# A change to a kernel

A Trainium2 kernel in raw Bass. Each change is traced through the code before it is run; then its result is given, and at the end why.

## The inputs

From the reference program:

~~~python
D_MODEL = 1024
BATCH = 1
SEQ = 2048
DEPTH = 1
DEC_BATCH = 1
DEC_SEQ = 32
PAST_LEN = 4096
CHUNK = 64
Q_BLOCK = 128
D_MIX = D_MODEL
RET_HEADS = 4
RET_DK = D_MIX // 2 // RET_HEADS
RET_DV = RET_DK
RET_WIDTH = RET_HEADS * RET_DV
DIFF_HEADS = 4
DIFF_DV = (D_MIX - RET_WIDTH) // DIFF_HEADS
DIFF_DK = DIFF_DV // 2
DIFF_WIDTH = DIFF_HEADS * DIFF_DV
IN_WIDTHS = (RET_HEADS * RET_DK, RET_HEADS * RET_DK, RET_WIDTH, RET_WIDTH,
             2 * DIFF_HEADS * DIFF_DK, 2 * DIFF_HEADS * DIFF_DK, DIFF_WIDTH)
D_IN = sum(IN_WIDTHS)
D_FF = 4 * D_MODEL
ROPE_THETA = 10000.0
NORM_EPS = 1e-6
SUBLN_EPS = 1e-5
NEG_INF = -1e30
kernel_name = 'hybrid_retention_diffattn_stream_step'
_drawn_inputs = setup_inputs
def setup_inputs(seed: int = 0) -> dict:
    key = jax.random.key(seed)
    ks = jax.random.split(key, 20)
    f32 = jnp.float32
    def gain(k, n):
        return 1.0 + 0.02 * jax.random.normal(k, (DEPTH, n), f32)
    return {
        'x_prompt': jax.random.normal(ks[0], (BATCH, SEQ, D_MODEL), f32),
        'x_sample': jax.random.normal(ks[1], (DEC_BATCH, DEC_SEQ, D_MODEL), f32),
        'cache_diff_k': jax.random.normal(ks[2], (DEPTH, DEC_BATCH, PAST_LEN, 2 * DIFF_HEADS, DIFF_DK), f32),
        'cache_diff_v': jax.random.normal(ks[3], (DEPTH, DEC_BATCH, PAST_LEN, DIFF_HEADS, DIFF_DV), f32),
        'state_ret': 0.5 * jax.random.normal(ks[4], (DEPTH, DEC_BATCH, RET_HEADS, RET_DK, RET_DV), f32),
        'norm_mix_pre': gain(ks[5], D_MODEL),
        'norm_mix_post': gain(ks[6], D_MODEL),
        'w_in': jax.random.normal(ks[7], (DEPTH, D_MODEL, D_IN), f32) * D_MODEL ** -0.5,
        'diff_subln': gain(ks[8], DIFF_DV),
        'lambda_q1': 0.1 * jax.random.normal(ks[9], (DEPTH, DIFF_DK), f32),
        'lambda_k1': 0.1 * jax.random.normal(ks[10], (DEPTH, DIFF_DK), f32),
        'lambda_q2': 0.1 * jax.random.normal(ks[11], (DEPTH, DIFF_DK), f32),
        'lambda_k2': 0.1 * jax.random.normal(ks[12], (DEPTH, DIFF_DK), f32),
        'w_out': jax.random.normal(ks[13], (DEPTH, D_MIX, D_MODEL), f32) * D_MIX ** -0.5,
        'norm_ffn_pre': gain(ks[14], D_MODEL),
        'norm_ffn_post': gain(ks[15], D_MODEL),
        'w_up': jax.random.normal(ks[16], (DEPTH, D_MODEL, D_FF), f32) * D_MODEL ** -0.5,
        'w_down': jax.random.normal(ks[17], (DEPTH, D_FF, D_MODEL), f32) * D_FF ** -0.5,
    }
def setup_inputs(seed=0):
    import zlib
    import numpy as np
    out = dict(_drawn_inputs(seed))
    spreads = {}
    factors = {'norm_mix_post': 3.687,
     'diff_subln': 4.524,
     'lambda_q1': 6.06,
     'lambda_k1': 8.0,
     'norm_ffn_pre': 13.34,
     'norm_ffn_post': 51.794,
     'lambda_q2': 8.0,
     'lambda_k2': 22.197}
    for name, (base, spread) in spreads.items():
        noise = np.random.default_rng([zlib.crc32(name.encode()), seed]).standard_normal(out[name].shape)
        drawn = base * np.exp(spread * noise) if base else spread * noise
        out[name] = __import__('jax').numpy.asarray(drawn.astype(out[name].dtype))
    for name, factor in factors.items():
        out[name] = (out[name] * factor).astype(out[name].dtype)
    return out
~~~

## The kernel

This version passes the check below. Parts that the changes do not touch are left out, as marked.

~~~python
import concourse.bass as bass
from concourse import mybir
from contextlib import ExitStack, contextmanager
import itertools
F32 = mybir.dt.float32
F32R = mybir.dt.float32r
BF16 = mybir.dt.bfloat16
ALU = mybir.AluOpType
ACT = mybir.ActivationFunctionType
AX = mybir.AxisListType
P = 128
CHUNK = 64
# ... lines 13 to 22 left out
def phase(nc):
    before = nc.snapshot_sems()
    with ExitStack() as ctx:
        yield ctx
# ... lines 27 to 37 left out
class Prep:
    def __init__(self, nc, ctx, tag, banks, d_model, rows, junk=None, in_place=False, depth=2):
        def sb(name, shape, dt=F32):
            return ctx.enter_context(nc.sbuf_tensor(f"{tag}_{name}", shape, dt))
# ... lines 42 to 65 left out
    def load(self, sp, src, u, t1=None, rows=P):
        if t1 is not None:
            sp.wait_ge(self.s_xT, t1 - 2)
        sp.dma_start(self.x[u][0:rows, :], src).then_inc(self.s_x[u], 16)
# ... lines 70 to 96 left out
    def act_hi(self, act, u, t1, n=P, pair=0):
        act.wait_ge(self.s_xT, t1)
        for b in range(2):
            self.nc.scalar.activation(self.hi[u][:, 4 * b:4 * b + 4, :], self.view(2 * pair + b, n),
                                      ACT.Copy).then_inc(self.s_hi, 1)
    def dve_lo(self, dve, u, t1, n=P, pair=0):
        for b in range(2):
            dve.wait_ge(self.s_hi, 2 * t1 - 1 + b)
            self.nc.vector.tensor_tensor(out=self.lo[u][:, 4 * b:4 * b + 4, :], in0=self.view(2 * pair + b, n),
                                         in1=self.hi[u][:, 4 * b:4 * b + 4, :].bitcast(F32),
                                         op=ALU.subtract).then_inc(self.s_lo, 1)
class Weights:
    def __init__(self, nc, ctx, tag, chunks, kt, staged=True, inner=None, like=None):
# ... lines 110 to 124 left out
        else:
            home = [inner if inner and c == chunks - 1 else ctx for c in range(chunks)]
            both = [[sb(f"w{n}{c}", [P, kt, N], F32R, home[c]) for n in ("hi", "lo")] for c in range(chunks)]
            self.hi, self.lo = zip(*both)
        self.pieces = [(c, k) for c in range(chunks) for k in range(0, kt, self.deep)]
# ... lines 130 to 132 left out
    def some(self, only):
        return list(enumerate(self.pieces))[only or slice(None)]
    def load(self, sp, w_kpn, col0, only=None):
        b = len(self.stage)
        for i, (c, k) in self.some(only):
            if i >= b:
                sp.wait_ge(self.s_lo, i - b + 1)
            sp.dma_start(self.stage[i % b], w_kpn[k:k + self.deep, :, col0 + c * N:col0 + (c + 1) * N]
                         .rearrange("k p n -> p k n")).then_inc(self.s_raw[i % b], 16)
    def act_hi(self, act, only=None):
        b = len(self.stage)
        for i, (c, k) in self.some(only):
            act.wait_ge(self.s_raw[i % b], 16 * (i // b + 1))
            self.nc.scalar.activation(self.hi[c][:, k:k + self.deep, :], self.stage[i % b],
                                      ACT.Copy).then_inc(self.s_hi, 1)
    def dve_lo(self, dve, only=None):
        b = len(self.stage)
        for i, (c, k) in self.some(only):
            dve.wait_ge(self.s_hi, i + 1)
            self.nc.vector.tensor_tensor(out=self.lo[c][:, k:k + self.deep, :], in0=self.stage[i % b],
                                         in1=self.hi[c][:, k:k + self.deep, :].bitcast(F32),
                                         op=ALU.subtract).then_inc(self.s_lo, 1)
# ... lines 155 to 174 left out
def retention_stage(nc, hold, ctx, banks, keep, shared, seq, dec, x_p, x_s, gain, w_in, rope_tab, ret_tab, ident_d, state_in,
                    ret_scratch, rows_scratch, state_p, state_s):
    nt = seq // P
    ntile = nt + 1
    def sb(name, shape, dt=F32):
        return ctx.enter_context(nc.sbuf_tensor(f"ret_{name}", shape, dt))
# ... lines 181 to 183 left out
    me = Stage()
    rope_a, rope_b = shared.rope_a, shared.rope_b
    wt = Weights(nc, hold, "retw", 4, 8, inner=ctx)
# ... lines 187 to 202 left out
    s_z = sem("z_ready")
    s_ropeq = sem("rope_terms")
    s_qk = sem("qk_rotated")
# ... lines 206 to 215 left out
    s_osc = sem("o_scaled")
# ... lines 217 to 224 left out
    wv = w_in.rearrange("(k p) n -> k p n", p=P)
# ... lines 226 to 228 left out
    def sync(sp):
        pre.load(sp, xv[0], 0)
# ... lines 231 to 233 left out
        wt.load(sp, wv, 0, slice(0, 4))
        sp.dma_start(rope[0][:], rv[0][:, 0:192]).then_inc(s_rope[0], 16)
        pre.load(sp, xv[1], 1)
        wt.load(sp, wv, 0, slice(4, 8))
        wt.load(sp, wv, 0, slice(8, 12))
        sp.dma_start(decay[:], ret_tab[:, 0:4 * P]).then_inc(s_decay, 16)
        wt.load(sp, wv, 0, slice(12, 16))
# ... lines 241 to 246 left out
        def store_rows(t):
            sp.wait_ge(pre.s_lo, 2 * t + 2)
            for i, part in enumerate((pre.hi[0], pre.lo[0])):
                sp.dma_start(rows_scratch[i, t], part[:].rearrange("p k n -> p (k n)").bitcast(F32)).then_inc(s_rows, 16)
        def ahead(t, n, u):
            store_rows(t)
            pre.load(sp, xv[t + 2], u, t + 3)
            sp.wait_ge(s_ropeq, 2 * t + 2)
            sp.dma_start(rope[u][:], rv[t + 2][:, 0:192]).then_inc(s_rope[u], 16)
            store(t + 1, n, u)
        tiles(sp, nt // 2 - 1, ahead)
# ... lines 258 to 265 stand in the diff
        yield "last whole tile stored"
        store(nt + 1, 0, 0)
        sp.wait_ge(s_S, nt + 2)
        sp.dma_start(state_p.rearrange("h d v -> d h v"),
                     state[0][:].rearrange("d (h v) -> d h v", h=4)).then_inc(s_fin, 16)
        sp.dma_start(state_s.rearrange("h d v -> d h v"),
                     state[1][:].rearrange("d (h v) -> d h v", h=4)).then_inc(s_fin, 16)
        yield "everything stored"
        sp.wait_ge(s_fin, 32)
        sp.wait_ge(s_rows, 32 * nt)
        sp.wait_ge(s_out[0], 16 * (nt // 2 + 2))
        sp.wait_ge(s_out[1], 16 * (nt // 2 + 1))
    def gpsimd(pool):
# ... lines 279 to 285 left out
        def body(t, n, u, dec_tile=False):
# ... lines 287 to 289 left out
            for i, dst in enumerate((qn, kn)):
                pool.wait_ge(s_ropeq, 2 * t + 1 + i)
                nc.gpsimd.tensor_tensor(out=dst[:], in0=rope_a[i][:], in1=rope_b[i][:],
                                        op=ALU.add).then_inc(s_qk, 1)
            pool.wait_ge(s_qk, 2 * t + 2)
# ... lines 295 to 304 left out
    def scalar(act, next_weights):
        pre.act_meansq(act, 0, 1, 1)
        pre.act_hi(act, 0, 1)
        wt.act_hi(act, slice(0, 8))
        pre.act_meansq(act, 1, 1, 2)
        wt.act_hi(act, slice(8, 16))
        def body(t, n, u, last=False, first=False):
            if not last:
                t2, n2, u2 = following(t, n, u)
                if not first:
                    pre.act_meansq(act, u2, n2, t2 + 1)
            act.wait_ge(s_z, 4 * t + 3)
            nc.scalar.activation(vn[:], Z[0][:], ACT.Copy).then_inc(s_v, 1)
            act.wait_ge(s_qkT, t + 1)
# ... lines 319 to 327 stand in the diff
            act.wait_ge(s_osc, t + 1)
            for h in range(4):
                nc.scalar.activation(pre.junk[:, h * P:(h + 1) * P], osc[:, h * P:(h + 1) * P], ACT.Square,
                                     accum_out=ssr[:, h:h + 1]).then_inc(s_ssr, 1)
            act.wait_ge(s_ssr, 4 * t + 4)
            nc.scalar.activation(msr[:], ssr[:], ACT.Copy, scale=1.0 / HD, bias=NORM_EPS).then_inc(s_msr, 1)
        body(0, 1, 0, first=True)
        body(1, 1, 1)
        tiles(act, nt // 2, body, 1)
        body(nt, nt // 2 + 1, 0, True)
    def vector(dve, next_weights):
# ... lines 339 to 341 left out
        pre.dve_lo(dve, 0, 1)
        wt.dve_lo(dve, slice(0, 8))
        def body(t, n, u, dec_tile=False, first=False):
# ... lines 345 to 351 left out
            for i in range(2):
                dve.wait_ge(s_z, 4 * t + 1 + i)
                z, zs = rope_views(Z[i][:], 4, 64)
                cos = rope[u][:, 0:64].unsqueeze(1).to_broadcast([P, 8, 64])
                sin = rope[u][:, 64:192].rearrange("p (a d) -> p a d", a=2).unsqueeze(1)\
                    .to_broadcast([P, 4, 2, 64])
                nc.vector.tensor_tensor(out=rope_a[i][:].rearrange("p (h d) -> p h d", d=64),
                                        in0=Z[i][:].rearrange("p (h d) -> p h d", d=64), in1=cos,
                                        op=ALU.mult)
                nc.vector.tensor_tensor(out=rope_b[i][:].rearrange("p (h a d) -> p h a d", a=2, d=64),
                                        in0=zs, in1=sin, op=ALU.mult).then_inc(s_ropeq, 1)
# ... lines 363 to 369 stand in the diff
                dve.wait_ge(s_decay, 16)
            dve.wait_ge(s_sc, t + 1)
            nc.vector.tensor_tensor(out=aT[:], in0=SC[:], in1=decay[:],
# ... lines 373 to 378 stand in the diff
                                    in1=small[:, 0:4].unsqueeze(2).to_broadcast([P, 4, P]),
                                    op=ALU.mult).then_inc(s_osc, 1)
            dve.wait_ge(s_st, t + 1)
            for h in range(4):
                hs = slice(h * P, (h + 1) * P)
                last = nc.vector.scalar_tensor_tensor(out=S[:, hs], in0=S[:, hs],
                                                      scalar=float(log2[h] ** length), in1=QT[:, hs],
                                                      op0=ALU.mult, op1=ALU.add)
            last.then_inc(s_S, 1)
# ... lines 388 to 390 left out
            for h in range(4):
                hs = slice(h * P, (h + 1) * P)
# ... lines 393 to 401 left out
    def tensor(pe):
        pe.wait_ge(s_ident, 16)
        pre.pe_transpose(pe, ident[:], 1)
        def body(t, n, u, dec_tile=False, first=False):
            S = state[1 if dec_tile else 0]
            pe.wait_ge(pre.s_lo, 2 * t + 2)
            wt.project(pe, 0, pre.hi[0], pre.lo[0], Z[0][:], first).then_inc(s_z, 1)
            wt.project(pe, 1, pre.hi[0], pre.lo[0], Z[1][:], first).then_inc(s_z, 1)
            pe.wait_ge(s_ropeq, 2 * t + 1)
            wt.project(pe, 2, pre.hi[0], pre.lo[0], Z[0][:], first).then_inc(s_z, 1)
            pe.wait_ge(s_qk, 2 * t + 2)
# ... lines 413 to 418 left out
            wt.project(pe, 3, pre.hi[0], pre.lo[0], Z[1][:], first).then_inc(s_z, 1)
# ... lines 420 to 429 left out
            for h in range(4):
                hs = slice(h * P, (h + 1) * P)
# ... lines 432 to 435 left out
            for h in range(4):
                hs = slice(h * P, (h + 1) * P)
# ... lines 438 to 446 left out
    me.sync, me.gpsimd, me.scalar, me.vector, me.tensor = sync, gpsimd, scalar, vector, tensor
    me.wt, me.s_z, me.s_xn, me.s_rows, me.s_v, me.s_g, me.s_osc = wt, s_z, pre.s_xn, s_rows, s_v, s_g, s_osc
    return me
def diff_projection_stage(nc, ctx, banks, keep, shared, before_it, seq, past, dec, rows_scratch, w_in, rope_tab, q_scratch,
                          k_p, v_p, k_s, v_s, cache_k, cache_v, subln, lambdas, mixd_scratch):
    nt = seq // P
# ... lines 453 to 458 left out
    def sb(name, shape, dt=F32):
        return ctx.enter_context(nc.sbuf_tensor(f"dp_{name}", shape, dt))
    def sem(name):
        return nc.alloc_semaphore(f"dp_{name}")
    me = Stage()
# ... lines 464 to 466 left out
    wt = Weights(nc, ctx, "dpw", 3, 8, like=before_it.wt)
# ... lines 468 to 470 left out
    Sall = sb("S", [P, 2 * keys])
# ... lines 472 to 476 left out
    KTc, AT, vlate = wt.raw, wt.raw[0], wt.raw[1]
# ... lines 478 to 487 left out
    s_z = sem("z_ready")
    s_ropeq = sem("rope_terms")
    s_qk = sem("qk_rotated")
# ... lines 491 to 503 left out
    wv = w_in.rearrange("(k p) n -> k p n", p=P)
# ... lines 505 to 529 left out
    def sync(sp, earlier):
# ... lines 531 to 550 left out
                sp.wait_ge(d_av, g - 1)
            for i in tiles_of(g):
                sp.dma_start(vst[i % 8][0:key_rows(i), :], vs if i == D - 1 else cvv[i])\
                    .then_inc(d_v[i % 8], 16)
        next(earlier)
        sp.wait_ge(before_it.wt.s_lo, len(before_it.wt.pieces))
        wt.load(sp, wv, 2048, slice(0, 4))
        load_rope(0)
        load_rope(1)
        for i, row in enumerate(lambdas):
# ... lines 561 to 569 stand in the diff
        for j in jobs:
            u, n = ring(j)
            m = rows(j)
            for s in range(3):
                if j:
                    slot = slot_of(j, s)
                    load_keys(slot + 2)
                    if A0 - 4 <= slot < A0 - 4 + 2 * nch and slot % 2 == A0 % 2:
                        load_values((slot - A0 + 4) // 2)
                if s == 2 and j + 2 <= nt:
                    load_rope(j + 2)
                if s < 2:
                    sp.wait_ge(s_qk, 2 * j + s + 1)
# ... lines 583 to 600 left out
    def gpsimd(pool):
        def load_rows(j):
            u = j % 2
            if j >= 2:
                pool.wait_ge(s_z, 3 * (j - 2) + 3)
            else:
                pool.wait_ge(before_it.s_z, 4 * nt + 4)
                pool.wait_ge(before_it.s_xn, nt + 1)
                pool.wait_ge(before_it.s_rows, 32 * nt)
# ... lines 610 to 615 left out
        for j in jobs:
# ... lines 617 to 622 left out
            for i in range(2):
                pool.wait_ge(s_ropeq, 2 * j + 1 + i)
                nc.gpsimd.tensor_tensor(out=qk[u][i][0:m, :], in0=rope_a[i][0:m, :], in1=rope_b[i][0:m, :],
                                        op=ALU.add).then_inc(s_qk, 1)
            if j and slot_of(j, 0) <= A0 + 2 * nch - 6 < slot_of(j, 3):
                pool.wait_ge(d_av, nch - 4)
                nc.gpsimd.memset(AT[:, (nch - 1) % 4, 0:P], 0.0).then_inc(d_zero, 1)
            if j and slot_of(j, 0) <= A0 + 2 * nch < slot_of(j, 3):
                pool.wait_ge(d_mo, 1)
                nc.gpsimd.tensor_tensor(out=ro[:], in0=mo[:], in1=half[:], op=ALU.pow).then_inc(d_ro, 1)
            if j + 2 <= nt:
                load_rows(j + 2)
# ... lines 635 to 642 stand in the diff
                c, n = i // 4, key_rows(i)
                if i % 4 == 0 and c >= 2:
                    act.wait_ge(d_qk, 2 * (c - 2) + 2)
                act.wait_ge(d_tr, 2 + i)
                nc.scalar.activation(KTc[c % 2][:, :, (i % 4) * P:(i % 4) * P + n],
                                     TD[(1 + i) % 2][:, :].rearrange("p (k n) -> p k n", k=4)[:, :, 0:n],
                                     ACT.Copy).then_inc(d_ev, 1)
        def decode(slot):
            if slot == 0:
# ... lines 652 to 665 left out
                    act.wait_ge(d_av, g - 3)
                if g == nch - 1:
                    act.wait_ge(d_zero, 1)
                    nc.scalar.activation(AT[0:n, g % 4, 0:P], TD[g % 2][0:n, 0:P], ACT.Copy)\
                        .then_inc(d_at, 1)
                else:
                    nc.scalar.activation(AT[:, g % 4, :], TD[g % 2][:], ACT.Copy).then_inc(d_at, 1)
            if slot == A0 + 2 * nch:
                act.wait_ge(d_osc, 1)
# ... lines 675 to 682 stand in the diff
        wt.act_hi(act, slice(8, None))
        for j in jobs:
            u, n = ring(j)
            m = rows(j)
            if j:
                decode(slot_of(j, 0))
                decode(slot_of(j, 1))
            if n >= 2:
                act.wait_ge(s_out[u], 48 * (n - 1))
            act.wait_ge(s_z, 3 * j + 3)
# ... lines 693 to 695 left out
    def vector(dve):
        def decode(slot):
# ... lines 698 to 715 left out
            for c in range(nch):
                if slot == 2 * nch + 4 + c // 3:
                    cols = slice(c * N, c * N + chunk(c))
# ... lines 719 to 724 left out
            if slot == A0 + 2 * nch + 1:
                dve.wait_ge(d_ro, 1)
                nc.vector.scalar_tensor_tensor(out=mixd[:], in0=osc[:], scalar=ro[:], in1=subw[:],
                                               op0=ALU.mult, op1=ALU.mult).then_inc(d_mix, 1)
        dve.wait_ge(s_const, 16 * 5)
        pair = lam.rearrange("p (a b) d -> p a b d", b=2)
        nc.vector.tensor_tensor(out=pair[:, :, 0, :], in0=pair[:, :, 0, :], in1=pair[:, :, 1, :],
                                op=ALU.mult).then_inc(s_lam, 1)
        nc.vector.tensor_scalar(subw[:], subw[:], 1.0 - LAMBDA_INIT, None, ALU.mult).then_inc(s_lam, 1)
# ... lines 734 to 740 stand in the diff
        dve.wait_ge(s_lam, 6)
        nc.vector.tensor_scalar(nlam[:], nlam[:], -LAMBDA_INIT, None, ALU.add).then_inc(s_lam, 1)
        dve.wait_ge(s_lam, 7)
        for j in jobs:
            u, n = ring(j)
            m = rows(j)
            dve.wait_ge(s_rope[u], 16 * n)
            for i in range(2):
                dve.wait_ge(s_z, 3 * j + 1 + i)
                if j:
                    dve.wait_ge(s_qk, 2 * (j - 1) + 1 + i)
# ... lines 752 to 764 left out
    def tensor(pe):
        def decode(slot):
            e = score_in(slot)
            if e is not None:
# ... lines 769 to 773 left out
                side = slice(g * DK, (g + 1) * DK)
# ... lines 775 to 778 left out
            if slot == 0:
                pe.wait_ge(s_qk, 1)
# ... lines 781 to 816 left out
        for j in jobs:
# ... lines 818 to 820 left out
            else:
                pe.wait_ge(before_it.s_v, nt + 1)
            if j:
                pe.wait_ge(s_ropeq, 2 * j - 1)
            if j == 1:
                pe.wait_ge(before_it.s_osc, nt + 1)
            wt.project(pe, 0, rows_h[u], rows_l[u], Z[0][:], j == 0).then_inc(s_z, 1)
            if j:
                decode(slot_of(j, 0))
                pe.wait_ge(s_ropeq, 2 * j)
            if j == 0:
                pe.wait_ge(before_it.s_g, nt + 1)
            wt.project(pe, 1, rows_h[u], rows_l[u], Z[1][:], j == 0).then_inc(s_z, 1)
            if j:
                decode(slot_of(j, 1))
                pe.wait_ge(s_v, j)
            wt.project(pe, 2, rows_h[u], rows_l[u], Z[2][:], j == 0).then_inc(s_z, 1)
# ... lines 838 to 844 stand in the diff
        def sb(name, shape, dt=F32):
            return ctx.enter_context(nc.sbuf_tensor(f"proj_{name}", shape, dt))
        shared = Stage()
        shared.rows_h, shared.rows_l = sb("hTh0", [P, 8, P], F32R), sb("hTl0", [P, 8, P], F32R)
        shared.rope = [sb(f"rope{u}", [P, 96]) for u in range(2)]
        shared.rope_a = [keep.kn, keep.qn]
        shared.rope_b = [sb(f"rope_b{i}", [P, N]) for i in range(2)]
        shared.lam = sb("lam", [P, 4 * DK])
        with ExitStack() as first:
            ret = retention_stage(nc, ctx, first, banks, keep, shared, *retention_args)
        dif = diff_projection_stage(nc, ctx, banks, keep, shared, ret, *diff_args)
        with nc.Block() as block:
            @block.sync
            def _(sp):
                dif.sync(sp, ret.sync(sp))
            @block.gpsimd
            def _(pool):
                ret.gpsimd(pool)
# ... lines 863 to 873 stand in the diff
                ret.tensor(pe)
                dif.tensor(pe)
def mix_stage(nc, ctx, banks, keep, seq, dec, x_p, x_s, q_scratch, ret_scratch, mixd_scratch, k_p, v_p, w_out, gain,
              x1_scratch):
    nt = seq // P
    heads = range(DIFF_HEADS)
    items = [(t, h) for t in range(nt) for h in heads]
    ntot = len(items)
    ident, subw, nlam = keep.ident, keep.subw, keep.nlam
    me = Stage()
    def sb(name, shape, dt=F32):
        return ctx.enter_context(nc.sbuf_tensor(f"mix_{name}", shape, dt))
# ... lines 886 to 890 left out
    Sall = sb("S", [P, 4 * seq])
    S = [[Sall[:, (2 * b + m) * seq:(2 * b + m + 1) * seq] for m in range(2)] for b in range(2)]
# ... lines 893 to 897 left out
    wt = Weights(nc, ctx, "mixw", 2, 8, staged=False)
    wt.stage = [V[:, nt - 8 + 2 * i:nt - 6 + 2 * i, :] for i in range(4)]
# ... lines 900 to 923 left out
    s_qk = sem("pair_bank_filled")
# ... lines 925 to 927 left out
    s_e = sem("exp")
    s_rl, s_r = sem("recip_sums"), sem("ratio")
    s_A = sem("combined")
    s_ATp = sem("AT_psum")
    s_o = sem("o_psum")
    s_osc = sem("o_scaled")
    s_so, s_mo, s_ro = sem("o_sumsq"), sem("o_meansq"), sem("o_rstd")
    s_mix = sem("mix_head")
# ... lines 936 to 939 left out
    wv = w_out.rearrange("(k p) n -> k p n", p=P)
# ... lines 941 to 946 left out
    last_item, DJ = ntot - 1, nt - 1
# ... lines 948 to 953 left out
    def chunks(t):
        return [(c, min(N, width(t) - c)) for c in range(0, width(t), N)]
    def groups(t):
        return [range(g, min(g + 4, t + 1)) for g in range(0, t + 1, 4)]
    def early(n):
        return min(2, len(chunks(items[n][0]))) if n < ntot else 0
# ... lines 960 to 963 left out
    sc_pair, m_pair = {}, {}
    def plan_pairs():
        u = itertools.count()
        for n in range(2):
            for i, _ in enumerate(chunks(items[n][0])):
                sc_pair[n, i] = next(u)
        for n, (t, h) in enumerate(items):
            if n + 2 < ntot:
                for i in range(early(n + 2)):
                    sc_pair[n + 2, i] = next(u)
            if h == 1 and t:
                m_pair[t - 1] = next(u)
            if n == last_item:
                m_pair[DJ] = next(u)
            if n + 2 < ntot:
                for i in range(early(n + 2), len(chunks(items[n + 2][0]))):
                    sc_pair[n + 2, i] = next(u)
# ... lines 981 to 1007 left out
    def sync(sp):
        def kqv(t):
# ... lines 1010 to 1015 left out
            if t == nt - 8:
                sp.wait_ge(wt.s_lo, 8)
            sp.dma_start(V[:, t, :], vv[t]).then_inc(s_vl[t], 16)
        def mix_rows(t):
            if t:
                sp.wait_ge(s_qk, 2 * m_pair[t - 1] + 1)
# ... lines 1022 to 1037 left out
        wt.load(sp, wv, 0, slice(0, 2))
        mix_rows(0)
        wt.load(sp, wv, 0, slice(2, 4))
        for t in range(nt):
            if t + 2 < nt:
                kqv(t + 2)
            if t == 0:
                wt.load(sp, wv, 0, slice(4, 6))
            if t + 1 < nt:
                mix_rows(t + 1)
            if t == 0:
                wt.load(sp, wv, 0, slice(6, 8))
            if t == 1:
                sp.dma_start(gain_b[:], gain.to_broadcast([P, 1024])).then_inc(s_gain, 16)
# ... lines 1052 to 1062 stand in the diff
        finish(DJ)
        residual_rows(nt)
        yield "last rows asked for"
        finish(nt)
    def gpsimd(pool):
        def corner(n):
            t, h = items[n]
            if n >= 2:
                pool.wait_ge(s_ATp, at_before[n - 1])
            for m in range(2):
# ... lines 1073 to 1091 left out
        for n, (t, h) in enumerate(items):
            if n + 2 < ntot:
# ... lines 1094 to 1100 left out
        rstd_o(ntot - 1)
# ... lines 1102 to 1104 left out
    def scalar(act):
# ... lines 1106 to 1114 left out
        def exp(n, m):
            if n >= ntot:
                return
            t, h = items[n]
            if m == 0:
                act.wait_ge(s_neg, n + 1)
                act.wait_ge(s_nm, n + 1)
            nc.scalar.activation(S[n % 2][m][:, 0:width(t)], S[n % 2][m][:, 0:width(t)], ACT.Exp,
                                 bias=nm[n % 2][:, m:m + 1], accum_out=l[n % 2][:, m:m + 1]).then_inc(s_e, 1)
        def AT_out(n, some):
            t, h = items[n]
            for g, blocks in list(enumerate(groups(t)))[some]:
                use = ("A", n, g)
                act.wait_ge(s_ATp, at_before[n] + g + 1)
                if n and g == 0:
                    act.wait_ge(s_o, n)
                m = len(blocks)
                nc.scalar.activation(AT[:, 4 * g:4 * g + m, :], bank_of(use)[:, 0:m * P].rearrange(
                    "p (k n) -> p k n", k=m), ACT.Copy).then_inc(freed(use), 1)
        def mT_hi(j):
            m = rows(j)
            for b in range(2):
                act.wait_ge(s_qk, 2 * m_pair[j] + 1 + b)
                nc.scalar.activation(mTh[:, 4 * b:4 * b + 4, 0:m], pair_banks(m_pair[j])[b][:, :].rearrange(
                    "p (k n) -> p k n", k=4)[:, :, 0:m], ACT.Copy).then_inc(s_mTh, 1)
        def meansq_o(n):
            act.wait_ge(s_osc, n + 1)
# ... lines 1142 to 1159 left out
            act.wait_ge(s_x1, j + 1)
            nc.scalar.activation(junk[0:m, :], xr[0:m, :], ACT.Square, accum_out=sx[0:m, :]).then_inc(s_sx, 1)
            act.wait_ge(s_sx, j + 1)
            if j:
                act.wait_ge(s_rx, j)
            nc.scalar.activation(mean_x[0:m, :], sx[0:m, :], ACT.Copy, scale=1.0 / 1024,
                                 bias=NORM_EPS).then_inc(s_mx, 1)
        kq(0)
        exp(0, 0)
# ... lines 1169 to 1176 stand in the diff
                mT_hi(t - 1)
            AT_out(n, slice(2, None))
            if n:
                meansq_o(n - 1)
            if h == 0 and t + 1 < nt:
                kq(t + 1)
            if h == 3 and t:
                if t >= 2:
                    meansq_x(t - 2)
# ... lines 1186 to 1189 left out
        meansq_o(ntot - 1)
        yield "last head's squares summed"
        y_out(nt - 2, 1)
        mT_hi(DJ)
        yield "decode rows rounded"
        meansq_y(nt - 2)
        yield "last whole row but one squared"
        meansq_x(nt - 2)
        y_out(DJ, 0)
        yield "decode rows' first half out"
# ... lines 1200 to 1202 left out
        yield "last rows rounded"
        meansq_x(DJ)
        y_out(nt, 0)
        yield "last rows' first half out"
        y_out(nt, 1)
        meansq_y(nt)
        yield "last rows squared"
        meansq_x(nt)
    def vector(dve):
        def copies(n, some):
            if n >= ntot:
# ... lines 1214 to 1216 left out
            for i, (c, cw) in list(enumerate(chunks(t)))[some]:
                if n >= 2:
                    dve.wait_ge(s_ATp, at_before[n - 2] + min(i + 1, len(groups(items[n - 2][0]))))
                for m in range(2):
                    u = sc_pair[n, i]
                    dve.wait_ge(s_qk, 2 * u + m + 1)
                    src, dst = pair_banks(u)[m], S[b][m]
                    whole = cw if c + cw < w else cw - CHUNK
                    last = nc.vector.tensor_scalar(dst[:, c:c + whole], src[:, 0:whole], 1.0, None, ALU.mult,
                                                   ALU.max, accum_out=mx[b][:, m, i + 1:i + 2])
                    if whole < cw:
                        last = nc.vector.tensor_scalar(dst[CHUNK:P, w - CHUNK:w], src[CHUNK:P, whole:cw], 1.0,
# ... lines 1229 to 1231 left out
        def negmax(n):
            if n >= ntot:
                return
            t, h = items[n]
            nch = len(chunks(t))
            dve.wait_ge(s_sc, 2 * sc_pair[n, nch - 1] + 2)
            nc.vector.tensor_reduce(out=nm[n % 2][:], in_=mx[n % 2][:, :, 0:nch + 1], axis=AX.X, op=ALU.max,
                                    negate=True).then_inc(s_nm, 1)
        def combine(n):
            t, h = items[n]
            b, w = n % 2, width(t)
            dve.wait_ge(s_e, 2 * n + 2)
            nc.vector.reciprocal(rl[b][:], l[b][:]).then_inc(s_rl, 1)
            dve.wait_ge(s_rl, n + 1)
            nc.vector.scalar_tensor_tensor(out=r[b][:], in0=l[b][:, 0:1], scalar=rl[b][:, 1:2],
                                           in1=nlam[:], op0=ALU.mult, op1=ALU.mult).then_inc(s_r, 1)
            dve.wait_ge(s_r, n + 1)
            for c, cw in chunks(t):
                nc.vector.scalar_tensor_tensor(out=S[b][0][:, c:c + cw], in0=S[b][1][:, c:c + cw],
                                               scalar=r[b][:], in1=S[b][0][:, c:c + cw], op0=ALU.mult,
                                               op1=ALU.add).then_inc(s_A, 1)
        def o_scaled(n):
            dve.wait_ge(s_o, n + 1)
            if n >= 2:
                dve.wait_ge(s_mix, n - 1)
            nc.vector.tensor_scalar(oscs[n % 2][:], O[:, (n % 2) * HD:(n % 2 + 1) * HD], rl[n % 2][:, 0:1], None,
                                    ALU.mult).then_inc(s_osc, 1)
        def mix_head(n):
            t, h = items[n]
            if h == 0 and t:
                dve.wait_ge(s_qk, 2 * m_pair[t - 1] + 2)
            dve.wait_ge(s_ro, n + 1)
            nc.vector.scalar_tensor_tensor(out=mix[:, N + h * HD:N + (h + 1) * HD], in0=oscs[n % 2][:],
                                           scalar=ro[n % 2][:], in1=subw[:], op0=ALU.mult,
                                           op1=ALU.mult).then_inc(s_mix, 1)
# ... lines 1267 to 1279 left out
                                           op0=ALU.mult, op1=ALU.mult).then_inc(s_yn, 1)
        def residual(j):
            m = rows(j)
            dve.wait_ge(s_x, 16 * (j + 1))
            dve.wait_ge(s_yn, j + 1)
            nc.vector.tensor_tensor(out=xr[0:m, :], in0=xr[0:m, :], in1=y[0:m, :], op=ALU.add).then_inc(s_x1, 1)
        for b in range(2):
            nc.vector.memset(mx[b][0:CHUNK, :, 0:1], NEG)
        for n in range(2):
            copies(n, slice(None))
# ... lines 1290 to 1295 stand in the diff
            if h == 2 and t >= 2:
                if t == 2:
                    dve.wait_ge(s_gain, 16)
                y_norm(t - 2)
            if h == 3 and t >= 2:
                residual(t - 2)
            if h == 1 and t:
                mT_lo(t - 1)
            copies(n + 2, slice(2, None))
# ... lines 1305 to 1313 stand in the diff
        mT_lo(DJ)
        yield "decode rows split"
        y_norm(nt - 2)
        residual(nt - 2)
        yield "last whole row but one finished"
        mT_lo(nt)
        yield "last rows split"
        y_norm(DJ)
        residual(DJ)
        yield "decode rows finished"
        y_norm(nt)
        residual(nt)
    def tensor(pe):
# ... lines 1327 to 1340 left out
        def scores(n, first, end):
            if n >= ntot:
# ... lines 1343 to 1347 left out
            for i, (c, cw) in list(enumerate(chunks(t)))[first:end]:
                u = sc_pair[n, i]
                pair_free(u)
                for m in range(2):
                    side = slice(m * DK, (m + 1) * DK)
                    nc.tensor.matmul(pair_banks(u)[m][:, 0:cw], qTs[t % 2][side, h, :], KT[side, h, c:c + cw],
                                     start=True, stop=True).then_inc(s_qk, 1)
        def mixT(j):
# ... lines 1356 to 1362 left out
            for b in range(2):
# ... lines 1364 to 1367 left out
                last.then_inc(s_qk, 1)
        def quarter(j, q):
            b, k0 = q // 2, 4 * (q % 2)
            if j == 0:
                pe.wait_ge(wt.s_lo, 2 * q + 2)
# ... lines 1373 to 1376 left out
            for k in range(k0, k0 + 4):
                for p, (l, r) in enumerate(parts(mTh, mTl, wt.hi[b], wt.lo[b])):
# ... lines 1379 to 1393 left out
        def weigh(n, g):
            t, h = items[n]
            gs = groups(t)
            if g == 0:
                if h == 0:
                    pe.wait_ge(s_vl[t], 16)
                if n:
                    pe.wait_ge(s_osc, n)
# ... lines 1402 to 1409 left out
        scores(0, 0, None)
        scores(1, 0, None)
        for n, (t, h) in enumerate(items):
            ng = len(groups(t))
            scores(n + 2, 0, 2)
# ... lines 1415 to 1420 left out
            if n == last_item:
                mixT(DJ)
            for g in range(ng):
                AT_in(n, g + 2)
                scores(n + 2, 2 + g, 3 + g)
                weigh(n, g)
            scores(n + 2, 2 + ng, None)
# ... lines 1428 to 1432 left out
        yield "last rows transposed"
        for j in (DJ, nt):
            for q in range(4):
                quarter(j, q)
                yield "quarter"
    me.sync, me.gpsimd, me.scalar, me.vector, me.tensor = sync, gpsimd, scalar, vector, tensor
    me.s_stored, me.stores = s_stored, 16 * (nt + 1)
    me.s_rx, me.roots, me.s_y, me.halves = s_rx, nt + 1, s_y, 2 * (nt + 1)
    return me
def ffn_stage(nc, ctx, banks, keep, before_it, seq, dec, x1_scratch, w_up, w_down, gain_pre, gain_post, y_p, y_s):
    nt = seq // P
# ... lines 1444 to 1453 left out
    me = Stage()
    def sb(name, shape, dt=F32):
        return ctx.enter_context(nc.sbuf_tensor(f"ffn_{name}", shape, dt))
# ... lines 1457 to 1481 left out
    s_whi, s_wlo = sem("weights_hi"), sem("weights_lo")
# ... lines 1483 to 1498 left out
    def columns(t):
        c = (t - (b1[0] if t in b1 else 0)) * P
        return slice(c, c + rows(t))
# ... lines 1502 to 1511 left out
    class Shape:
        def __init__(self, b):
# ... lines 1514 to 1520 left out
            self.whole = [i for i in range(self.nb) if rows(self.tiles[i]) == P]
            self.downs = [(i, n) for i in self.whole for n in range(2)]
            self.order = self.whole[0:2] + [i for i in range(self.nb) if i not in self.whole] + self.whole[2:]
# ... lines 1524 to 1568 left out
    def sync(sp, mixing):
        def piece_up(g, i):
            sp.dma_start(raw[i][:].rearrange("p (k n) -> p k n", k=4),
                         upv[i][g]).then_inc(s_raw[i], 16)
        def piece_down(g, i):
            sp.dma_start(raw[i][:], dnv[i][g]).then_inc(s_raw[i], 16)
        def x_tile(t):
            if before(t) is not None:
                sp.wait_ge(s_xT, 2 * before(t) + 2)
            sp.dma_start(x[slots[t]][0:rows(t), :], x1v[t][0:rows(t), :]).then_inc(s_x[slots[t]], 16)
        next(mixing)
        x_tile(0)
# ... lines 1581 to 1588 stand in the diff
        next(mixing)
        x_tile(7)
        for s in shapes:
            w0 = 4 * G * s.b
            for i in range(2):
                sp.wait_ge(s_wlo, w0 + 1 + i)
                piece_up(1, i)
            for t in (8, 9, 10, 11) if s.b == 0 else (14, 15, 16):
                x_tile(t)
# ... lines 1598 to 1600 left out
            if s.b == 0:
                next(mixing, None)
                sp.wait_ge(before_it.s_rx, before_it.roots)
                sp.dma_start(gain_b[:], gain_post.to_broadcast([P, 1024])).then_inc(s_gain_f, 16)
            def step(g, e, last, near):
# ... lines 1606 to 1620 left out
                if changing:
                    x_tile(12)
                    x_tile(13)
# ... lines 1624 to 1666 left out
    def scalar(act, mixing):
# ... lines 1668 to 1681 left out
        def meansq_f(s, p):
            i, t, c = finished(s.b, p)
            m = rows(t)
            if i in s.whole:
# ... lines 1686 to 1715 left out
        for s in shapes:
            w0 = 2 * G * s.b
            fu = s.first_units
            if s.b == 0:
                next(mixing)
                up_hi(1)
                next(mixing)
                x_hi(0)
                next(mixing)
                x_hi(1)
                next(mixing)
                x_hi(2)
                x_hi(3)
                next(mixing)
                x_hi(4)
                x_hi(5)
                next(mixing)
# ... lines 1733 to 1769 left out
            else:
                next(mixing)
            down_hi(w0 + 3)
            if s.b == 0:
                next(mixing, None)
# ... lines 1775 to 1797 left out
    def vector(dve, mixing):
# ... lines 1799 to 1872 left out
                    nc.vector.tensor_copy(part, Dn[i % s.rd][:]).then_inc(s_add, 1)
                else:
                    nc.vector.tensor_tensor(out=part, in0=Dn[i % s.rd][:], in1=part,
                                            op=ALU.add).then_inc(s_add, 1)
        dve.sem_inc(s_add, 4)
        next(mixing)
        for s in shapes:
            w0 = 4 * G * s.b
            fu = s.first_units
# ... lines 1882 to 1888 stand in the diff
                x_lo(0)
                next(mixing)
                norm_x(2)
                x_lo(1)
                norm_x(3)
                x_lo(2)
                norm_x(4)
                x_lo(3)
                next(mixing)
                norm_x(5)
                x_lo(4)
                next(mixing)
# ... lines 1901 to 1950 left out
            if s.b == 0:
                next(mixing, None)
            down_lo(w0 + 4)
            if s.b == 0:
                nc.vector.tensor_reduce(out=pick[:], in_=ident[:].rearrange("p (j m) -> p m j", m=dec), axis=AX.X,
                                        op=ALU.add).then_inc(s_pick, 1)
                dve.wait_ge(before_it.s_stored, before_it.stores)
                dve.wait_ge(before_it.s_rx, before_it.roots)
            def step(g, e, last, near):
# ... lines 1960 to 1967 left out
                elif not last:
                    for tile in s.whole:
# ... lines 1970 to 1981 left out
        for p, i in enumerate(s.order):
            if i in s.whole:
# ... lines 1984 to 1990 left out
    def tensor(pe, mixing):
# ... lines 1992 to 2028 left out
        def down(s, g, e, only=None):
# ... lines 2030 to 2033 left out
            if s.b == 0 and isinstance(g, int) and g == 0:
                pe.wait_ge(before_it.s_y, before_it.halves)
# ... lines 2036 to 2072 left out
        def decode_down(g, e):
# ... lines 2074 to 2077 left out
            for n in range(2):
                for f in range(FG):
                    rows_out = slice((FG * n + f) * dec, (FG * n + f + 1) * dec)
# ... lines 2081 to 2084 left out
        def decode_sum():
            pe.wait_ge(s_dqs, 1)
            pe.wait_ge(s_pick, 1)
            for n in range(2):
                side = slice(n * P // 2, (n + 1) * P // 2)
                last = nc.tensor.matmul(U[n][0:dec, :], pick[side, :], rh[0][side, :], start=True, stop=True)
            last.then_inc(s_ds, 1)
        for s in shapes:
            if s.b == 0:
                next(mixing)
                x_transpose(0)
                next(mixing)
                x_transpose(1)
                next(mixing)
                x_transpose(2)
                next(mixing)
                x_transpose(3)
                next(mixing)
                x_transpose(4)
                next(mixing)
                x_transpose(5)
                next(mixing)
# ... lines 2107 to 2111 left out
                next(mixing)
                next(mixing, None)
# ... lines 2114 to 2133 left out
            def step(g, e, last, near):
                if not last:
                    up(s, g + 1)
                if s.b == 0 and near and not last:
                    pe.wait_ge(s_h, s.u0 + G * s.ku)
                    for tile in s.whole:
# ... lines 2140 to 2148 left out
    me.sync, me.gpsimd, me.scalar, me.vector, me.tensor = sync, gpsimd, scalar, vector, tensor
    return me
def mix_ffn_phase(nc, banks, keep, mix_args, ffn_args):
    with phase(nc) as ctx:
        keep.s_half = nc.alloc_semaphore("half_set")
# ... lines 2154 to 2173 left out
def tables(seq, past, dec):
# ... lines 2175 to 2187 left out
    dec_t = np.exp(-lg[None, :, None] * (m[:, None, None] + 1)) * (m[:, None, None] <= m[None, None, :])
    scale = float(HD) ** -0.5
    up = np.exp(lg[None] * (m[:, None] + 1))
    kf = scale * np.exp(lg[None] * (P - 1 - m[:, None]))
    kd = scale * np.exp(lg[None] * np.maximum(dec - 1 - m[:, None], 0)) * (m[:, None] < dec)
    ret = np.concatenate([dec_t.reshape(P, 4 * P), up, kf, kd], axis=1).astype(f)
    return rope, ret, np.eye(P, dtype=f)
def hybrid_stream_step(nc, ins, outs, seq, past, dec):
    y_p, y_s, k_p, v_p, state_p, k_s, v_s, state_s = outs
    banks = [nc.alloc_psum_tensor(f"bank{i}", [P, N], F32) for i in range(8)]
# ... lines 2198 to 2203 left out
    keep.kn, keep.qn = (nc.alloc_sbuf_tensor(f"kept_{n}", [P, N], F32) for n in ("kn", "qn"))
    lambdas = [ins["lambda_" + n] for n in ("q1", "k1", "q2", "k2")]
    with ExitStack() as ctx:
        keep.subw = ctx.enter_context(nc.sbuf_tensor("kept_subw", [P, HD], F32))
        keep.nlam = ctx.enter_context(nc.sbuf_tensor("kept_nlam", [P, 1], F32))
# ... lines 2209 to 2243 left out
~~~

## The check

Each version is built for the chip and then run in the instruction-level simulator with its race detector on. The run must end, and the outputs must be finite and agree with the reference within bounds. A version can fail by a data race, a semaphore race, a deadlock, NaN or inf, wrong values, a read of memory that it has not written, or a refusal by the build. The simulator fills memory that was never written with NaN and refuses most reads of bytes that still belong to an earlier tile.

## Change 1, to the kernel above

~~~diff
--- before.py
+++ after.py
@@ -258,8 +258,8 @@
         pre.load(sp, x_s[0], 0, nt + 1, dec)
         sp.wait_ge(s_ropeq, 2 * nt - 2)
         sp.dma_start(rope[0][:], rv[nt][:, 0:192]).then_inc(s_rope[0], 16)
+        store_rows(nt - 2)
         yield "last rows asked for"
-        store_rows(nt - 2)
         store(nt - 1, 0, 0)
         store_rows(nt - 1)
         store(nt, 0, 1)
@@ -319,9 +319,11 @@
             nc.scalar.activation(qT[:], QT[:], ACT.Copy).then_inc(s_qkTs, 1)
             nc.scalar.activation(kT[:], KT[:], ACT.Copy, scale=float(HD) ** -0.5).then_inc(s_qkTs, 1)
             if last:
-                next_weights(act)
+                next_weights[0](act)
             act.wait_ge(s_z, 4 * t + 4)
             nc.scalar.activation(gate[:], Z[1][:], ACT.Silu).then_inc(s_g, 1)
+            if last:
+                next_weights[1](act)
             if not last:
                 act.wait_ge(s_rows, 32 * t2)
                 pre.act_hi(act, 0, t2 + 1)
@@ -363,7 +365,7 @@
                 if first:
                     wt.dve_lo(dve, slice(8 + 4 * i, 12 + 4 * i))
             if dec_tile:
-                next_weights(dve)
+                next_weights[0](dve)
             if first:
                 pre.dve_xn(dve, u2, t2 + 1)
                 dve.wait_ge(s_small, 16)
@@ -373,6 +375,8 @@
                                     op=ALU.mult).then_inc(s_a, 1)
             if not dec_tile:
                 pre.dve_lo(dve, 0, t2 + 1)
+            else:
+                next_weights[1](dve)
             dve.wait_ge(s_o, t + 1)
             nc.vector.tensor_tensor(out=osc[:].rearrange("p (h d) -> p h d", h=4),
                                     in0=O[:].rearrange("p (h d) -> p h d", h=4),
@@ -561,9 +565,8 @@
             sp.dma_start(lam[:, i, :], row.to_broadcast([P, DK])).then_inc(s_const, 16)
         sp.dma_start(subw[:], subln.to_broadcast([P, HD])).then_inc(s_const, 16)
         next(earlier)
-        wt.load(sp, wv, 2048, slice(4, 8))
+        wt.load(sp, wv, 2048, slice(4, None))
         next(earlier)
-        wt.load(sp, wv, 2048, slice(8, None))
         sp.wait_ge(before_it.s_z, 4 * nt + 4)
         load_keys(0)
         load_keys(1)
@@ -635,8 +638,13 @@
     def first_weights_hi(act):
         act.wait_ge(before_it.s_z, 4 * nt + 1)
         wt.act_hi(act, slice(0, 4))
+    def second_weights_hi(act):
+        act.wait_ge(before_it.s_z, 4 * nt + 2)
+        wt.act_hi(act, slice(4, 8))
     def first_weights_lo(dve):
         wt.dve_lo(dve, slice(0, 4))
+    def second_weights_lo(dve):
+        wt.dve_lo(dve, slice(4, 8))
     def scalar(act):
         def keys_out(slot):
             for i in keys_in(slot):
@@ -675,8 +683,6 @@
                 nc.scalar.activation(junk[:], osc[:], ACT.Square, accum_out=so[:]).then_inc(d_so, 1)
                 act.wait_ge(d_so, 1)
                 nc.scalar.activation(mo[:], so[:], ACT.Copy, scale=1.0 / HD, bias=SUBLN_EPS).then_inc(d_mo, 1)
-        act.wait_ge(before_it.s_z, 4 * nt + 2)
-        wt.act_hi(act, slice(4, 8))
         act.wait_ge(s_lam, 4)
         nc.scalar.activation(le[:], lsum[:], ACT.Exp).then_inc(s_lam, 1)
         act.wait_ge(before_it.s_z, 4 * nt + 3)
@@ -734,7 +740,7 @@
         dve.wait_ge(s_lam, 2)
         nc.vector.tensor_reduce(out=lsum[:, 0:1], in_=lam[:, 0, :], axis=AX.X, op=ALU.add).then_inc(s_lam, 1)
         nc.vector.tensor_reduce(out=lsum[:, 1:2], in_=lam[:, 2, :], axis=AX.X, op=ALU.add).then_inc(s_lam, 1)
-        wt.dve_lo(dve, slice(4, None))
+        wt.dve_lo(dve, slice(8, None))
         dve.wait_ge(s_lam, 5)
         nc.vector.tensor_tensor(out=nlam[:], in0=le[:, 1:2], in1=le[:, 0:1], op=ALU.subtract)\
             .then_inc(s_lam, 1)
@@ -838,7 +844,7 @@
             if j:
                 decode(slot_of(j, 2))
     me.sync, me.gpsimd, me.scalar, me.vector, me.tensor = sync, gpsimd, scalar, vector, tensor
-    me.first_weights_hi, me.first_weights_lo = first_weights_hi, first_weights_lo
+    me.weights_hi, me.weights_lo = (first_weights_hi, second_weights_hi), (first_weights_lo, second_weights_lo)
     return me
 def projection_phase(nc, banks, keep, dec, retention_args, diff_args):
     with phase(nc) as ctx:
@@ -863,11 +869,11 @@
                 dif.gpsimd(pool)
             @block.scalar
             def _(act):
-                ret.scalar(act, dif.first_weights_hi)
+                ret.scalar(act, dif.weights_hi)
                 dif.scalar(act)
             @block.vector
             def _(dve):
-                ret.vector(dve, dif.first_weights_lo)
+                ret.vector(dve, dif.weights_lo)
                 dif.vector(dve)
             @block.tensor
             def _(pe):
@@ -1052,11 +1058,13 @@
                 residual_rows(0)
             if t == nt - 2:
                 decode_mix_rows()
+            if t == nt - 1:
+                sp.wait_ge(s_qk, 2 * sc_pair[last_item, len(chunks(nt - 1)) - 1] + 2)
+                yield "all scores taken"
             if t >= 2:
                 finish(t - 2)
                 residual_rows(t - 1)
-        sp.wait_ge(s_qk, 2 * sc_pair[last_item, len(chunks(nt - 1)) - 1] + 2)
-        yield "all scores taken"
+        yield "last whole row but one asked for"
         finish(nt - 2)
         residual_rows(DJ)
         yield "decode rows asked for"
@@ -1169,8 +1177,12 @@
         exp(0, 1)
         for n, (t, h) in enumerate(items):
             exp(n + 1, 0)
-            AT_out(n, slice(0, 2))
-            exp(n + 1, 1)
+            if t < 4:
+                exp(n + 1, 1)
+                AT_out(n, slice(0, 2))
+            else:
+                AT_out(n, slice(0, 2))
+                exp(n + 1, 1)
             if 1 <= n <= 8:
                 wt.act_hi(act, slice(n - 1, n))
             if h == 1 and t:
@@ -1241,6 +1253,8 @@
             t, h = items[n]
             b, w = n % 2, width(t)
             dve.wait_ge(s_e, 2 * n + 2)
+            if n >= 2:
+                dve.wait_ge(s_osc, n - 1)
             nc.vector.reciprocal(rl[b][:], l[b][:]).then_inc(s_rl, 1)
             dve.wait_ge(s_rl, n + 1)
             nc.vector.scalar_tensor_tensor(out=r[b][:], in0=l[b][:, 0:1], scalar=rl[b][:, 1:2],
@@ -1290,6 +1304,8 @@
             negmax(n)
         for n, (t, h) in enumerate(items):
             combine(n)
+            if n >= 2:
+                mix_head(n - 2)
             if n:
                 o_scaled(n - 1)
             copies(n + 2, slice(0, 2))
@@ -1305,9 +1321,7 @@
             negmax(n + 2)
             if 1 <= n <= 8:
                 wt.dve_lo(dve, slice(n - 1, n))
-            if n:
-                mix_head(n - 1)
-        yield "last weights combined"
+        mix_head(ntot - 2)
         o_scaled(ntot - 1)
         mix_head(ntot - 1)
         yield "mixed rows complete"
@@ -1581,8 +1595,10 @@
         sp.dma_start(gain_x[:], gain_pre.to_broadcast([P, 1024])).then_inc(s_gain, 16)
         for i in range(2):
             piece_up(0, i)
-        for t in (1, 2, 3, 4):
+        for t in (1, 2, 3):
             x_tile(t)
+        next(mixing)
+        x_tile(4)
         next(mixing)
         x_tile(5)
         x_tile(6)
@@ -1882,7 +1898,6 @@
             if s.b == 0:
                 dve.wait_ge(s_gain, 16)
                 norm_x(0)
-                next(mixing)
                 norm_x(1)
                 up_lo(0)
                 next(mixing)
~~~

### Trace

1. Hunks in order.
   - Retention sync: `store_rows(nt - 2)` moves before a yield.
   - Retention act and dve: `next_weights` becomes a pair; the second half goes after `gate` (act) and after `aT` (dve).
   - dif sync: `wt.load(..., slice(4, None))` replaces `slice(4, 8)` plus `slice(8, None)`, before the third `next(earlier)`.
   - dif act and dve: pieces 4 to 7 are removed there and live in the new helpers; plumbing follows.
   - Mix sync: "all scores taken" moves into trip t = nt-1, and a yield is added after the loop.
   - Mix act: for t < 4, `exp(n + 1, 1)` precedes `AT_out(n, 0:2)`.
   - Mix dve: wait `s_osc >= n-1` in `combine`; `mix_head(n - 2)` runs after `combine(n)`; the yield "last weights combined" goes.
   - ffn sync gains one `next` before `x_tile(4)`; ffn dve loses one before `norm_x(1)`.

2. `store_rows(nt - 2)`, nt = 16: it waits `pre.s_lo >= 30`. The line before it waits `s_ropeq >= 30`, so tile 14 has been projected, and PE's tile 14 waited `pre.s_lo >= 30`. The wait is already met. The overwrite of `pre.hi[0]` by `act_hi` waits `s_rows`, which now rises earlier. No new stall.

3. Who guards the aliased weights? dif's `Weights(..., like=before_it.wt)` reuses retention's storage. `second_weights_hi` waits `before_it.s_z >= 66` (4*16+2), the end of projection 1 of the decode tile, the same number the removed line carried. Pieces 4 to 7 are chunk 1 (12 pieces, four per chunk, the slices and chunk waits agreeing). The lo half waits `s_hi` 5 to 8, raised by act after that wait, so PE has finished with lo[1] too. Ordered.

4. Is there a cycle in the last retention tile? Act: qT, kT, pieces 0-3, wait `s_z >= 68`, gate, pieces 4-7. Dve: rope, lo 0-3, wait `s_sc`, `aT`, lo 4-7, then `s_o`. PE's projection 3 stands before the score and output products in the listing and asks for `s_qk`, which GpSimd's adds of the rope terms raise, and the rope terms, which dve issued earlier. Nothing act needs for `s_z >= 68` sits behind dve's lo 4-7 in the printed lines.

5. Loads for those pieces: `wt.load(slice(4, None))` waits `s_lo >= i - b + 1`. With b = 4, pieces 4-7 wait 1-4 (first helper) and pieces 8-11 wait 5-8 (second helper, now within retention dve). Before them sync must pass `store(nt - 1)`, `store_rows(nt - 1)` and `store(nt, 0, 1)`, which concern tiles 14 and 15, completed before the decode tile's tail. The third `next(earlier)` holds `store(nt + 1, 0, 0)` and the state stores; no printed line of the decode tile waits for them. The number of staging buffers is set in left-out lines; an earlier retirement of `s_lo` only helps any size.

6. Does PE now run too early? dif projection 1 of j = 0 formerly could not start until dif.vector had lo 4-7, after all retention dve work. Now it may start sooner. It writes Z[1] under `before_it.s_g >= nt+1`, the last gate read of retention's Z[1]. Projection 0 has `s_v`. Projection 2 needs pieces 8-11, whose lo still comes from dif.vector. The lost implicit order is covered by explicit waits.

7. dif act: `s_lam >= 4`, `le` gives 5, then hi 8-11. dif dve: lsum gives 4, lo 8-11 waits `s_hi` 9-12, then `s_lam >= 5`. Indices run 0-3, 4-7, 8-11 once each on both engines, in order.

8. Mix dve order. Trip n = 2: combine(2) waits `s_osc >= 1`, then mix_head(0), o_scaled(1). Trip 3: `s_osc >= 2`, mix_head(1), o_scaled(2). End, ntot = 64: combine(63) waits `s_osc >= 62`, mix_head(61), o_scaled(62); afterwards mix_head(62), o_scaled(63), mix_head(63). Each head is mixed once in order. Is rl[b] overwritten while o_scaled(n-2) reads it? The old protection was mix_head(n-2) in the previous trip; the new wait `s_osc >= n-1` takes its place. r[b] is covered too, because `s_osc` n-1 implies `s_o` and so PE's use of `s_A`.

9. oscs and ro: o_scaled(n-1) rewrites the buffer of item n-3, with `s_mix >= n-2`; mix_head(n-2) is already issued, giving n-1. rstd_o(n-1) follows `s_mo`, which follows `s_osc >= n`, which follows mix_head(n-3), the last reader of that ro slot. The statistics buffers keep their order because mix_head(n-2), with `s_ro >= n-1`, still precedes o_scaled(n-1), as before.

10. Could mix_head(n-2) deadlock? Row 4, h = 1: n = 17, mix_head(15) raises `s_mix` to 16, what mixT(3) needs. It needs act's meansq_o(15), in act's trip 16, which waits `s_osc >= 16` from dve's trip 16. PE's mixT(3) belongs to trip 17, and `mT_lo(3)` follows in the same dve trip, after mix_head(15). mix_head(16) waits for mixT(3) and sits in trip 18. Every edge points to an earlier trip or an earlier place in the trip.

11. Act swap for t < 4: exp(n+1, 1) touches S[(n+1)%2][1] and l column 1. `exp(n + 1, 0)` has already waited `s_neg` and `s_nm >= n+2`, covering both halves. AT_out(n) reads PSUM only. negmax(n+3) follows combine(n+1) with `s_e >= 2n+4`. The swap adds no dependency.

12. Mix sync at t = 15: the awaited scores are issued in PE's trip 61 (h = 1). All k/q/v and mix rows were requested by t = 14. finish(13), behind the wait, serves residual(13) at h = 3, so PE does not need it. The ffn work between the yields (x_tile(0), gain, two pieces, x_tile(1..3)) shows no wait for first-use slots. Rows 0-3 of `x1_scratch` were stored many rows ago; xr reuse orders those stores.

13. What memory do these early loads overwrite? Before, sync had also passed `finish(13)`, hence dve's residual(13). Now only the last scores bound it. That suits storage whose last reader is the score matmuls (KT, q). The ffn allocation is in left-out lines, so this stays a residual risk without a printed failure.

14. Yield counts: sync has one more yield and one more `next`. Dve has one fewer of each; norm_x(0) now follows mix_head(63). PE's last weigh precedes its transposes of x, so o_scaled(63) does not depend on norm_x(0). Balanced.

15. Weighing: no step reaches a failure. The riskiest new accesses are the ffn loads right after "all scores taken", closed by the `s_qk` wait that moved with the yield, and the rl rewrite, closed by `dve.wait_ge(s_osc, n - 1)`. The forecast is that the version passes.

Verdict before the run: it passes the check (chance of passing: 80 in 100).

### Result

The version passed the check. It also gave the right result on a Trainium2 chip.

## Why change 1 passed

A near version failed with a data race:

~~~text
RaceCondition: Single-core race (core 0)
WRITE(mix_rl1) without proper synchronization with prior op READ(mix_rl1) which is DVE instruction #1407, but this WRITE is only synchronized with DVE instructions through #1403.
Prior Instruction I-9134 : DVE TensorScalarPtr wait:S[mix_mix_head]>=60 out=[dt.float32@mix_osc1_set:[[128, 128], [1, 128]]] in=[dt.float32@bank6_set+128:[[512, 128], [1, 128]], dt.float32@mix_rl1_set:[[2, 128], [1, 1]]] op0=AluOpType.mult reverse0=False op1=AluOpType.bypass reverse1=False apply_transpose=False is_tensor_scalar_addr=False is_scalar_tensor_tensor=False is_tensor_tensor_scan=False negate_second_output=False  update:S[mix_o_scaled]++1
[cut]
~~~

From that version to this one:

~~~diff
--- before.py
+++ after.py
@@ -1254,4 +1254,6 @@
             b, w = n % 2, width(t)
             dve.wait_ge(s_e, 2 * n + 2)
+            if n >= 2:
+                dve.wait_ge(s_osc, n - 1)
             nc.vector.reciprocal(rl[b][:], l[b][:]).then_inc(s_rl, 1)
             dve.wait_ge(s_rl, n + 1)
~~~

The place most easily broken is the reuse of `rl[b]`. `combine(n)` overwrites with `reciprocal` the buffer that `o_scaled(n - 2)` reads as its scalar. In the old order trip n-1 ended with `mix_head(n - 2)`. Its wait `s_ro >= n - 1` lies behind `meansq_o(n - 2)` and so behind that `o_scaled`. The change moves `mix_head(n - 2)` after `combine(n)`, so that cover is gone. `dve.wait_ge(s_osc, n - 1)` replaces it: `o_scaled(n - 2)` makes increment n-1.

The near version lacks exactly this wait. Its prior read waits `S[mix_mix_head]>=60` and uses `mix_osc1` and `mix_rl1`, so it is `o_scaled(61)`. The write is then likely the `reciprocal` of `combine(63)`, the only later writer of `rl[1]`. Its remaining wait, `s_e >= 128`, proves only older work, since act issues `exp(63, ...)` in trip 62 before `meansq_o(61)`. The message agrees: ordered through #1403, read at #1407. With the line, `combine(63)` waits `s_osc >= 62`, the increment of `o_scaled(61)`.

The deciding rule is in the message and the Trainium skill's VectorE page: order on the Vector queue alone does not make a dependent access safe, though the skill's measurement is of read-after-write. The moved weight pieces keep their waits `4 * nt + 2` and `s_hi`.

The trace in hindsight. The forecast was right. Step 8 decided it: it named `mix_head(n-2)` in the previous trip as the old protection and the new `s_osc` wait as its replacement, and the near version's race confirms that pairing. Step 5 took b = 4 for the staging buffers, a value set in left-out lines. Step 12's reuse of `xr` and stores of `x1_scratch`, step 13's storage aliases, and step 14's order of PE transposes also rested on left-out lines. The pass settles these doubts for this version: the early loads made no race or hang in the simulator, and the chip run gave the right result.

To carry over. When a consumer that carried a semaphore wait is moved behind a buffer's next write, check that a wait or an explicit drain ahead of the write on its engine still covers the buffer's last reader, on the same Vector queue too, and recount that cover for the last trip.
